# A change to a kernel

A Trainium2 kernel in Tile. Each change is traced through the code before it is run; then its result is given, and at the end why.

## The inputs

From the reference program:

~~~python
D_MODEL = 1024
BATCH = 1
SEQ = 512
DEPTH = 1
SSM_GROUP_CH = 16
SSM_WIDTH = D_MODEL // 2
SSM_GROUPS = SSM_WIDTH // SSM_GROUP_CH
SSM_STATE = 64
DT_MIN = 1e-3
DT_MAX = 1e-1
GMLP_WIDTH = D_MODEL // 2
GMLP_HEADS = 8
GMLP_HEAD_DIM = GMLP_WIDTH // GMLP_HEADS
CHUNK = 128
PROJ_WIDTH = SSM_WIDTH + 2 * GMLP_WIDTH + 2 * D_MODEL
N_EXPERTS = 32
TOP_K = 4
D_EXPERT = D_MODEL
SWIGLU_LIMIT = 7.0
SWIGLU_ALPHA = 1.702
ROUTE_BLOCK = 128
N_MOD = 6
EPS = 1e-6
kernel_name = 'hybrid_s5_gmlp_moe_block'
_first_inputs = setup_inputs
_narrow_inputs = setup_inputs
~~~

The reference program's inputs, by name, type and shape:

~~~text
x: float32 [1, 512, 1024]
c: float32 [1, 1024]
ada_w: float32 [1, 1024, 6144]
ada_b: float32 [1, 6144]
norm1_g: float32 [1, 1024]
w_in: float32 [1, 1024, 3584]
ssm_a_re: float32 [1, 32, 64]
ssm_a_im: float32 [1, 32, 64]
ssm_log_dt: float32 [1, 32]
ssm_b_re: float32 [1, 32, 64, 16]
ssm_b_im: float32 [1, 32, 64, 16]
ssm_c_re: float32 [1, 32, 16, 64]
ssm_c_im: float32 [1, 32, 16, 64]
ssm_d: float32 [1, 512]
ssm_glu_w: float32 [1, 512, 512]
ssm_glu_b: float32 [1, 512]
w_branch_a: float32 [1, 512, 1024]
gmlp_ln_g: float32 [1, 512]
gmlp_ln_b: float32 [1, 512]
gmlp_ws: float32 [1, 8, 128, 128]
gmlp_bs: float32 [1, 8, 128]
w_branch_b: float32 [1, 512, 1024]
w_out: float32 [1, 1024, 1024]
norm2_g: float32 [1, 1024]
router_w: float32 [1, 1024, 32]
router_b: float32 [1, 32]
moe_w_in: float32 [1, 32, 1024, 2048]
moe_b_in: float32 [1, 32, 2048]
moe_w_out: float32 [1, 32, 1024, 1024]
moe_b_out: float32 [1, 32, 1024]
final_g: float32 [1024]
~~~

## The kernel

This version passes the check below. Parts that the changes do not touch are left out, as marked.

~~~python
import math
from contextlib import ExitStack, nullcontext
import concourse.bass as bass
import concourse.tile as tile
from concourse import mybir
from concourse.bass import ds
from concourse._compat import with_exitstack
F32 = mybir.dt.float32
F32R = mybir.dt.float32r
BF16 = mybir.dt.bfloat16
I32 = mybir.dt.int32
U32 = mybir.dt.uint32
AF = mybir.ActivationFunctionType
OP = mybir.AluOpType
MAGIC = 12582912.0
TWO_PI_A = 6.28125
TWO_PI_B = 0.0019350051879882812
TWO_PI_C = 2.0 * math.pi - TWO_PI_A - TWO_PI_B
INV_TWO_PI = 1.0 / (2.0 * math.pi)
LN2_A = 0.693359375
LN2_B = math.log(2.0) - LN2_A
EPS = 1e-6
RSQRT_MAGIC = 1597463007.0
S, D = 512, 1024
NE, TOPK, DE = 32, 4, 1024
SLOT = 32
NBMAX = S // SLOT
LIMIT, ALPHA = 7.0, 1.702
def dap(src, offset, dims):
    return bass.AP(tensor=src.tensor, offset=src.offset + offset, ap=dims)
@with_exitstack
def tile_hybrid_block(ctx: ExitStack, tc: tile.TileContext, x, c, ada_w, ada_b, norm1_g, w_in,
# ... lines 33 to 38 left out
    PS = bass.MemoryType.PSUM
    const = ctx.enter_context(tc.tile_pool(name="const", bufs=1))
    big = ctx.enter_context(tc.tile_pool(name="big", bufs=nh))
    dram = ctx.enter_context(tc.tile_pool(name="dram", bufs=1, space=bass.MemoryType.DRAM))
    front = ExitStack()
    sm = front.enter_context(tc.tile_pool(name="sm", bufs=1))
    sst = ExitStack()
    ssm = sst.enter_context(tc.tile_pool(name="ssm", bufs=1, side="right"))
    wst = ExitStack()
    wsp = wst.enter_context(tc.tile_pool(name="wsp", bufs=3))
    psg = front.enter_context(tc.tile_pool(name="psg", bufs=4, space=PS))
    psm = front.enter_context(tc.tile_pool(name="psm", bufs=4, space=PS))
    def H(shape, dt=F32, name="h"):
        return big.tile(shape, dt, tag="H", name=name)
    def G():
        return psg.tile([128, 512], F32, tag="g", name="g")
    def M():
        return psm.tile([128, 512], F32, tag="m", name="m")
    def dump(name, ap):
        if dbg is not None and name in dbg:
            gp.dma_start(dbg[name], ap)
    jp = sm.tile([128, 128], I32, name="jp")
    gp.iota(jp, pattern=[[1, 128]], base=0, channel_multiplier=-1)
    ident = const.tile([128, 128], F32, name="ident")
    v.tensor_scalar(ident, jp, 0.0, None, op0=OP.is_equal)
    halfpi = const.tile([128, 1], F32, name="halfpi")
    v.memset(halfpi, math.pi / 2)
    iota_c = sm.tile([128, 128], F32, name="iota_c")
    gp.iota(iota_c, pattern=[[1, 128]], base=0, channel_multiplier=0,
            allow_small_or_imprecise_dtypes=True)
    ET = mybir.EngineType
# ... lines 70 to 72 left out
    rt, sml = ssm.tile([128, 128], F32, name="rt"), ssm.tile([128, 34], F32, name="sml")
    rows, cR = sm.tile([64, 128], F32, name="rows"), sm.tile([8, 128], F32, name="cR")
# ... lines 75 to 85 left out
    def quarter_rows(src, offset):
        t = wsp.tile([128, 256], F32, tag="rb", bufs=3, name="rb")
        gp.dma_start(t, dap(src, offset, [[256, 4], [0, 32], [1, 256]]))
        return t
    def ada_load(vec):
        t = []
        for kk in range(4):
            w = H([128, 2, 1024], name="adaw")
            sy.dma_start(w, dap(ada_w, 2 * kk * 128 * 6144 + vec * 1024,
                                [[6144, 128], [128 * 6144, 2], [1, 1024]]))
            t.append(w)
        return t
    def wload(src, width, k0, col, n=4):
        w = H([128, 4, 512], name="wraw")
        for k in range(0, 4, n):
            sy.dma_start(w[:, k:k + n],
                         dap(src, (k0 + k) * 128 * width + col, [[width, 128], [128 * width, n], [1, 512]]))
        return w
    def wloads(src, width, K, col):
        return [wload(src, width, k0, col) for k0 in range(0, K, 4)]
# ... lines 106 to 131 left out
    def rsqrt_steps(dst, ms, pool, n):
        t = pool.tile([128, n], F32, tag="rs_t", bufs=2, name="rs_t")
        u = pool.tile([128, n], F32, tag="rs_u", bufs=2, name="rs_u")
        yield v.tensor_scalar(t, ms, EPS, None, op0=OP.add)
        yield v.tensor_scalar(dst.bitcast(I32), t.bitcast(I32), -0.5, RSQRT_MAGIC, op0=OP.mult, op1=OP.add)
        for _ in range(3):
            yield v.tensor_mul(u, dst, dst)
            yield v.tensor_mul(u, u, t)
            yield v.tensor_scalar(u, u, -0.5, 1.5, op0=OP.mult, op1=OP.add)
            yield v.tensor_mul(dst, dst, u)
    def rsqrt_of(dst, ms, pool, n):
        for _ in rsqrt_steps(dst, ms, pool, n):
            pass
    def split(dst_hi, dst_lo, src, lo=v):
        sc.activation(dst_hi, src, AF.Copy)
        lo.tensor_sub(dst_lo, src, dst_hi)
    later = []
    class Later:
        def __init__(self, engine):
            self.engine = engine
        def __getattr__(self, op):
            return lambda *a, **k: later.append(lambda: getattr(self.engine, op)(*a, **k))
    lv, ls = Later(v), Later(sc)
    def later_run(n):
        for f in later[:n]:
            f()
        del later[:n]
    def tt(shape, name):
        return ssm.tile([128] + list(shape), F32, name=name)
# ... lines 161 to 166 left out
    cT = sm.tile([128, 8], F32, name="cT")
    sc.activation(cT, cps[:, 0:8], AF.Silu)
    vecs = sm.tile([128, 36], F32, name="vecs")
    b0_c, b1_c, g1_c = vecs[:, 0:8], vecs[:, 8:16], vecs[:, 16:24]
    glu_bc, bs_c = vecs[:, 24:28], vecs[:, 28:36]
    are, aim = cols[:, 0:16], cols[:, 16:32]
# ... lines 173 to 187 left out
    ki = ssm.tile([128, 16], I32, name="ki")
# ... lines 189 to 194 left out
    def reduce_angle(dst, src, kt):
        lv.tensor_scalar(kt, src, INV_TWO_PI, MAGIC, op0=OP.mult, op1=OP.add)
        lv.tensor_scalar(kt, kt, MAGIC, None, op0=OP.subtract)
        lv.scalar_tensor_tensor(dst, kt, -TWO_PI_A, src, op0=OP.mult, op1=OP.add)
        lv.scalar_tensor_tensor(dst, kt, -TWO_PI_B, dst, op0=OP.mult, op1=OP.add)
        lv.scalar_tensor_tensor(dst, kt, -TWO_PI_C, dst, op0=OP.mult, op1=OP.add)
        lv.tensor_scalar(dst, dst, -math.pi, math.pi, op0=OP.max, op1=OP.min)
# ... lines 202 to 218 left out
    LB = tt([2, 4, 16], "LB")
    LC = tt([2, 4, 16], "LC")
# ... lines 221 to 224 left out
    def cmul(dr, di, ar, ai, br, bi, p, q):
        lv.tensor_mul(p, ar, br)
        lv.tensor_mul(q, ai, bi)
        lv.tensor_sub(dr, p, q)
        lv.tensor_mul(p, ar, bi)
        lv.tensor_mul(q, ai, br)
        lv.tensor_add(di, p, q)
# ... lines 232 to 254 left out
    CB = tt([2, 4, 16], "CB")
# ... lines 256 to 269 left out
    ssq8, ssq = sm.tile([128, 2, 4], F32, name="ssq8"), sm.tile([128, 4], F32, name="ssq")
# ... lines 271 to 275 left out
    cTr = sm.tile([128, 8, 32], F32, name="cTr")
    ones32 = sm.tile([128, 32], F32, name="ones32")
# ... lines 278 to 281 left out
    rstd1 = sm.tile([128, 4], F32, name="rstd1")
# ... lines 283 to 291 left out
    between = []
    def between_run(n):
        for f in between[:n]:
            f()
        del between[:n]
    def ada_products(vec, w):
        ada_rows[vec] = w, quarter_rows(ada_b, 1024 * vec), quarter_rows(norm2_g, 0) if vec == 4 else None
        a = w[0][:, 0]
        between.append(lambda: v.tensor_scalar(a, a, cT[:, 0:1], None, op0=OP.mult))
        for k in range(1, 8):
            between.append(lambda k=k: v.scalar_tensor_tensor(a, w[k // 2][:, k % 2], cT[:, k:k + 1], a,
                                                              op0=OP.mult, op1=OP.add))
    def ada_sum(w):
        ps = M()
        for q in range(4):
            pe.matmul(ps[32 * q:32 * q + 32, 0:256], ones32, w[0][:, 0, 256 * q:256 * q + 256], start=True, stop=True)
        return ps
    def to_cols(row, name):
        ps = M()
        for j in range(2):
            pe.transpose(ps[:, 128 * j:128 * j + 128], row[:, 128 * j:128 * j + 128], ident)
        col = const.tile([128, 8], F32, name=name)
        v.tensor_copy(col.rearrange("p (q j) -> p q j", j=2),
                      ps[:, 0:256].rearrange("p (j q r) -> p q j r", j=2, q=4)[:, :, :, 0])
        return col
    splits, split_done = [], [0]
    def product(acts, channel_major, evac, raws, lo=gp):
        P = dict(acts=acts, cm=channel_major, evac=evac, ws={}, base=len(splits), n=len(acts) // 2)
        for kp in range(P["n"]):
            splits.append((P, kp, raws[kp // 2][:, 2 * (kp % 2):2 * (kp % 2) + 2, :], lo))
        return P
    def split_to(n):
        for P, kp, raw, lo in splits[split_done[0]:n]:
            whi = wsp.tile([128, 2, 512], F32R, tag="whi", name="whi")
            wlo = wsp.tile([128, 2, 512], F32R, tag="wlo", name="wlo")
            split(whi, wlo, raw, lo)
            P["ws"][kp] = (whi, wlo)
        split_done[0] = max(split_done[0], min(n, len(splits)))
# ... lines 330 to 344 left out
    def step(P, kp, ahead=2, bank=G):
        if kp == 0:
            P["ps"] = [bank() for _ in range(4)]
        split_to(P["base"] + kp + 1 + ahead)
        for m in range(4):
            block(P, kp, m)
    def steps(P, ahead=2, bank=G):
        for kp in range(P["n"]):
            step(P, kp, ahead, bank)
    def expand(dre, dim, coef, xre, xim, tmp, k0, neg):
        def cc(i):
            return coef[:, i, :, k0:k0 + 4].rearrange("p t k -> p k t").unsqueeze(3).to_broadcast([128, 4, 4, 16])
        def xx(a_):
            return a_[:, k0:k0 + 4].unsqueeze(2).to_broadcast([128, 4, 4, 16])
        re, im, p, q = [tmp[:, n].rearrange("p (k t h) -> p k t h", k=4, t=4) for n in range(4)]
# ... lines 360 to 372 left out
    def operators_b(qd):
        expand(Be[qd][0], Be[qd][1], CB, bre, bim, ex[qd][:, 1], 4 * qd, False)
    def transposed_b(qd):
        for a_ in range(2):
            ps = M()
            for j in range(4):
                pe.transpose(ps[:, 128 * j:128 * j + 128], Be[qd][a_][:, j], ident)
            sc.activation(BT[a_][:, 4 * qd:4 * qd + 4].rearrange("p a b -> p (a b)"), ps, AF.Copy)
    def t2(shape=(128, 512), name="t2"):
        return wsp.tile(list(shape), F32, tag="t2", bufs=2, name=name)
# ... lines 383 to 385 left out
    us = dram.tile([512, 4, 128], F32, name="us")
    zs = dram.tile([128, 16, 128], F32, name="zs")
    uT = []
    def evac_u(m, ps):
        if m == 0:
            uT.append(H([128, 4, 4, 128], name="uT"))
        sc.activation(uT[0][:, m], ps.rearrange("p (c t) -> p t c", t=4), AF.Copy)
        if m % 2:
            nc.scalar.dma_start(us[128 * m - 128:128 * m + 128].rearrange("(m p) t c -> p m t c", p=128),
                                uT[0][:, m - 1:m + 1])
    pu = product(hT, True, evac_u, raw_in[0])
# ... lines 397 to 399 left out
    a1, sh1 = sm.tile([128, 8], F32, name="a1"), sm.tile([128, 8], F32, name="sh1")
# ... lines 401 to 422 left out
    def h_in(k):
        hps[k] = ps = M()
        for i in range(4):
            pe.transpose(ps[:, 128 * i:128 * i + 128], xt[i // 2][:, i % 2, 128 * k:128 * k + 128], ident)
    def h_low():
        if low[0]:
            v.tensor_sub(*low[0])
        low[0] = None
    def h_out(k):
        h32 = t2(name="h32")
        v.tensor_scalar(h32, hps[k], a1[:, k:k + 1], sh1[:, k:k + 1], op0=OP.mult, op1=OP.add)
        sc.activation(hT[k][0], h32, AF.Copy)
        h_low()
        low[0] = (hT[k][1], h32, hT[k][0])
# ... lines 437 to 470 left out
        for a_ in range(2):
            gp.memset(Be[qd][a_], 0.0)
    BT = [H([128, 16, 128], name="BT") for _ in range(2)]
# ... lines 474 to 510 left out
    CC = [H([128, 16, 128], name="CC") for _ in range(2)]
    IM = H([128, 16, 4, 32], name="IM")
# ... lines 513 to 545 left out
    U = H([128, 16, 128], name="U")
    for t in range(4):
        sy.dma_start(U[32 * t:32 * t + 32], dap(us, 128 * t, [[512, 32], [32 * 512, 16], [1, 128]]))
    pidx = ssm.tile([128, 4], F32, name="pidx")
    pi = sm.tile([128, 2], I32, name="pi")
# ... lines 551 to 575 left out
    def scan_in(qd):
        k0 = 4 * qd
        vps = []
        for a in range(2):
            ps = M()
            for j in range(4):
                pe.matmul(ps[:, 128 * j:128 * j + 128], BT[a][:, k0 + j], U[:, k0 + j], start=True, stop=True)
            vps.append(ps)
        cq, sq = [a[:, k0:k0 + 4].rearrange("p a b -> p (a b)") for a in (ct, st)]
        wk = H([128, 4, 512], name="wk")
# ... lines 586 to 596 left out
        ss = wsp.tile([128, 2, 4, 129], F32, tag="ss", bufs=1, name="ss")
# ... lines 598 to 609 left out
    def scan_out(qd):
        k0, ss = 4 * qd, state[qd]
        ps = M()
        for j in range(4):
            o = ps[:, 128 * j:128 * j + 128]
            pe.matmul(o, IM[:, k0 + j].rearrange("p a b -> p (a b)"), U[:, k0 + j], start=True, stop=False)
            pe.matmul(o, CC[0][:, k0 + j], ss[:, 0, j, 0:128], start=False, stop=False)
            pe.matmul(o, CC[1][:, k0 + j], ss[:, 1, j, 0:128], start=False, stop=True)
        zq = U[:, k0:k0 + 4]
        sc.activation(zq.rearrange("p a b -> p (a b)"), ps, AF.Gelu_apprx_tanh)
        nc.scalar.dma_start(zs[:, k0:k0 + 4], zq)
    sig = {}
    def gate(g, half, raws, lo=gp):
        sig[g, half] = t = H([128, 4, 512], name="sig")
        return product(hT, True, lambda m, ps, t=t: sc.activation(t[:, m], ps, AF.Sigmoid), raws, lo)
    scan_in(0)
    step(pgv, 0)
# ... lines 627 to 646 left out
    rows4 = dram.tile([4, 1024], F32, name="rows4")
    ada_rows = {}
    def ada_row(vec, r):
        between_run(8)
        w, rv, g2_ = ada_rows[vec]
        ps = ada_sum(w)
        if vec == 4:
            v.scalar_tensor_tensor(rv, ps[:, 0:256], 1.0, rv, op0=OP.add, op1=OP.add)
            v.tensor_mul(rv, rv, g2_)
        else:
            v.tensor_add(rv, ps[:, 0:256], rv)
        gp.dma_start(dap(rows4, 1024 * r, [[256, 4], [1, 256]]), rv[0:128:32, :])
        return rv
# ... lines 660 to 667 left out
    bst, mv = sm.tile([128, 4, 6], F32, name="bst"), sm.tile([128, 4, 2], F32, name="mv")
# ... lines 669 to 672 left out
    rstdv = sm.tile([128, 4], F32, name="rstdv")
# ... lines 674 to 689 left out
    for hh in range(4):
        ps = M()
        for j in range(2):
            hd = 2 * hh + j
            hs = slice(64 * hd, 64 * hd + 64)
            o = ps[:, 256 * j:256 * j + 256].rearrange("p (n c) -> p n c", n=4)
            pe.matmul(o, wsr[:, 1, hd], gv[:, :, hs], start=True, stop=True)
            v.scalar_tensor_tensor(gu[:, :, hs], o, bs_c[:, hd:hd + 1], gu[:, :, hs], op0=OP.add, op1=OP.mult)
    step(pg01, 3)
# ... lines 699 to 713 left out
    step(pg10, 2)
    raw_b.append(wloads(w_branch_b, 1024, 4, 512))
    def branch_b(half):
        t = sig[1, half]
        return product(umT, True, lambda m, ps: v.tensor_mul(t[:, m], ps, t[:, m]), raw_b[half])
    pb = [branch_b(0)]
    step(pg10, 3)
# ... lines 721 to 730 left out
    def evac_glu(m, ps):
        t = t2(name="gs")
        sc.activation(t, ps, AF.Sigmoid, bias=glu_bc[:, m:m + 1])
        v.tensor_mul(zt[:, m], t, zt[:, m])
        sc.activation(ahi[:, m], zt[:, m], AF.Copy)
        if low[0]:
            v.tensor_sub(*low[0])
        low[0] = (alo[:, m], zt[:, m], ahi[:, m])
        if m == 3:
            v.tensor_sub(*low[0])
            low[0] = None
# ... lines 742 to 761 left out
    sh2r = ada_row(3, 2)
    pglu = product([(zhi[:, k], zlo[:, k]) for k in range(4)], True, evac_glu, raw_glu)
    pb.append(branch_b(1))
    ada5 = ada_load(5)
    ada_products(5, ada5)
# ... lines 767 to 770 left out
    aT = [(ahi[:, k], alo[:, k]) for k in range(4)]
    pa = [product(aT, True, evac_a(half), raw_a[half], v) for half in range(2)]
    sst.close()
    mc = ctx.enter_context(tc.tile_pool(name="mc", bufs=1, side="right", reuse_waits="tile"))
# ... lines 775 to 785 left out
    qsel = mc.tile([128, 3, 128], F32, bufs=1, name="qsel")
    esel = mc.tile([128, 16], F32, bufs=1, name="esel")
    si = H([128, 4, 128], I32, name="si")
    sf = H([128, 4, 128], name="sf")
    gp.iota(si[:, 0], pattern=[[1, 4], [0, 32]], base=0, channel_multiplier=0)
# ... lines 791 to 805 left out
    acc = dram.tile([S + 64, 1024], F32, name="acc")
    hrow = dram.tile([S, 1024], F32, name="hrow")
    acc4, acc2 = acc.rearrange("t (q d) -> (t q) d", q=4), acc.rearrange("t (q d) -> (t q) d", q=2)
    hrow4, hrow2 = hrow.rearrange("t (q d) -> (t q) d", q=4), hrow.rearrange("t (q d) -> (t q) d", q=2)
    rc = mc.tile([128, 576], F32, name="rc")
# ... lines 811 to 824 left out
    def scale_columns(half):
        for t in raw_o[half]:
            gp.tensor_mul(t, t, g1[:, 512 * half:512 * half + 512].unsqueeze(1).to_broadcast([128, 4, 512]))
    scale_columns(0)
    x2 = []
    for i in range(2):
        t = H([128, 2, 1024], name="x2")
        sy.dma_start(t, dap(x, i * 256 * 1024, [[1024, 128], [128 * 1024, 2], [1, 1024]]))
        x2.append(t)
    step(pa[0], 0)
    cps = M()
# ... lines 836 to 840 left out
    cps = M()
    pe.matmul(cps[:, 0:32], one_row, rb, start=True, stop=True)
    v.tensor_copy(lbias, cps[:, 0:32])
    raw_o.append(wloads(w_out, 1024, 8, 512))
    scale_columns(1)
    W = {}
    def weight_loads():
        for e in range(n_exp):
            W[e] = ([], [])
            for k in range(8):
                t = H([128, 2, 1024], name="wi")
                nc.sync.dma_start(t, dap(moe_w_in, (e * 1024 + 128 * k) * 2048, [[2048, 128], [1, 2048]]))
                W[e][0].append(t)
                yield
            for k in range(4):
                t = H([128, 2, 1024], name="wo")
                nc.sync.dma_start(t, dap(moe_w_out, (e * 1024 + 256 * k) * 1024,
                                         [[1024, 128], [128 * 1024, 2], [1, 1024]]))
                W[e][1].append(t)
                yield
    loads, loaded = weight_loads(), [0]
    def prefetch(upto_):
        while loaded[0] < upto_ and next(loads, 1) is None:
            loaded[0] += 1
    gate2q = mc.tile([128, 256], F32, bufs=1, name="gate2q")
    gate2h = mc.tile([128, 512], F32, bufs=1, name="gate2h")
    for q in range(4):
        nc.scalar.dma_start(gate2q[32 * q:32 * q + 32], dap(rows4, 3072 + 256 * q, [[0, 32], [1, 256]]))
    for q in range(2):
        nc.scalar.dma_start(gate2h[64 * q:64 * q + 64], dap(rows4, 3072 + 512 * q, [[0, 64], [1, 512]]))
    po = [product(mT, False, lambda m, ps, half=half: after_out(half, m, ps), raw_o[half], v) for half in range(2)]
    steps(pa[1], 2, M)
    step(po[0], 0)
    step(po[0], 1)
    tri = sm.tile([128, 128], BF16, name="tri")
    v.tensor_scalar(tri, jp, 0.0, None, op0=OP.is_gt)
    ones = sm.tile([128, 128], BF16, name="ones")
    v.memset(ones, 1.0)
    pidf = sm.tile([128, 3], F32, name="pidf")
    pii = sm.tile([128, 2], I32, name="pii")
# ... lines 881 to 885 left out
    offs = mc.tile([128, 4], F32, name="offs")
# ... lines 887 to 892 left out
    reps = mc.tile([128, 5, 128], F32R, name="reps")
    v.tensor_copy(reps[:, 0].rearrange("p (a b) -> p a b", a=2), ident[:, 0:64].unsqueeze(1).to_broadcast([128, 2, 64]))
    for j in range(4):
        v.tensor_copy(reps[:, 1 + j].rearrange("p (a b) -> p a b", a=4),
                      ident[:, 32 * j:32 * j + 32].unsqueeze(1).to_broadcast([128, 4, 32]))
    rep64, rep32 = [reps[:, 0]], [reps[:, 1 + j] for j in range(4)]
    tok4 = sm.tile([128, 4], F32, name="tok4")
    for i in range(4):
        v.tensor_scalar(tok4[:, i:i + 1], ptok, float(128 * i + 1), None, op0=OP.add)
    hx = wsp.tile([128, 2, 4, 129], F32, tag="ss", bufs=1, name="hx").rearrange("p a b c -> p (a b c)")
    ssq2, rstd2 = sm.tile([128, 2, 4], F32, name="ssq2"), sm.tile([128, 4], F32, name="rstd2")
    lg = sm.tile([128, 4, 32], F32, name="lg")
    lps = {}
    m8, i8 = sm.tile([128, 4, 8], F32, name="m8"), sm.tile([128, 4, 8], U32, name="i8")
    wts, wsum, negm = [sm.tile([128, 4, n], F32, name=m) for n, m in ((4, "wts"), (1, "wsum"), (1, "negm"))]
    mk = hx[:, 512:768].bitcast(BF16).rearrange("p (i k e) -> p i k e", i=4, k=4)
    pos = mc.tile([128, 16], F32, name="pos")
# ... lines 910 to 913 left out
    pos2 = mc.tile([128, 16], F32, name="pos2")
    gp.tensor_copy(iota_l, iota_c)
    def transposes(i, j):
        xx = x2[i // 2][:, i % 2, 512 * j:512 * j + 512]
        ps = M()
        for k in range(4):
            pe.transpose(ps[:, 128 * k:128 * k + 128], xx[:, 128 * k:128 * k + 128], ident)
        xT = wsp.tile([128, 512], F32, tag="t2", bufs=2, name="xT")
        sc.activation(xT, ps, AF.Copy)
        return xT
    def logits(i, j, xT):
        ps = M()
        if j:
            pe.matmul(ps[:, 0:32], ident, lg[:, i], start=True, stop=False)
        for k in range(4):
            pe.matmul(ps[:, 0:32], xT[:, 128 * k:128 * k + 128], rw[:, 4 * j + k], start=(j == k == 0), stop=(k == 3))
        if j:
            lps[i] = ps[:, 0:32]
        else:
            sc.activation(lg[:, i], ps[:, 0:32], AF.Copy)
    def after_out(half, m, ps):
        xx = x2[m // 2][:, m % 2]
        hs = slice(512 * half, 512 * half + 512)
        v.tensor_add(xx[:, hs], ps, xx[:, hs])
        sc.activation(hx[:, 0:512], xx[:, hs], AF.Square, scale=1.0 / 32.0, accum_out=ssq2[:, half, m:m + 1])
        if half:
            nc.sync.dma_start(acc[128 * m:128 * m + 128], xx)
            prefetch(pf[m + 1])
    def norm(i):
        y = rstd2[:, i:i + 1]
        t, u = [sm.tile([128, 1], F32, tag=n, bufs=2, name=n) for n in ("rs1", "rs2")]
        yield v.tensor_scalar(t, ssq2[:, 0, i:i + 1], ssq2[:, 1, i:i + 1], EPS, op0=OP.add, op1=OP.add)
        yield v.tensor_scalar(y.bitcast(I32), t.bitcast(I32), -0.5, RSQRT_MAGIC, op0=OP.mult, op1=OP.add)
        yield v.tensor_scalar(t, t, -0.5, None, op0=OP.mult)
        for _ in range(3):
            yield v.tensor_scalar(u, y, y, t, op0=OP.mult, op1=OP.mult)
            yield v.scalar_tensor_tensor(y, u, 1.5, y, op0=OP.add, op1=OP.mult)
    def choose(i):
        y, ns = rstd2[:, i:i + 1], slice(4 * i, 4 * i + 4)
        yield v.scalar_tensor_tensor(lg[:, i], lps[i], y, lbias, op0=OP.mult, op1=OP.add)
        yield v.max(m8[:, i], lg[:, i])
        yield v.max_index(i8[:, i], m8[:, i], lg[:, i])
        yield v.tensor_tensor(mk[:, i], i8[:, i, 0:4].unsqueeze(2).to_broadcast([128, 4, 32]), i32, op=OP.is_equal)
        sc.activation(negm[:, i], m8[:, i, 0:1], AF.Copy, scale=-1.0)
        sc.activation(wts[:, i], m8[:, i, 0:4], AF.Exp, bias=negm[:, i], accum_out=wsum[:, i])
        sc.activation(rv[:, ns, 0], mk[:, i], AF.Copy, scale=tok4[:, i:i + 1])
    def scaled(i):
        xx = x2[i // 2][:, i % 2]
        h2 = xx if i < 3 else H([128, 1024], name="h2")
        sc.activation(h2, xx, AF.Copy, scale=rstd2[:, i:i + 1])
        nc.scalar.dma_start(hrow[128 * i:128 * i + 128], h2)
    def placed_from(i):
        pps = M()
        for j in range(i):
            for k in range(4):
                pe.matmul(pps[:, 0:32], ones, mk[:, j, k], start=(j == k == 0), stop=False)
        return pps
    def placed(i, pps):
        for k in range(4):
            pe.matmul(pps[:, 0:32], tri, mk[:, i, k], start=(i == k == 0), stop=(k == 3))
    def weights(i):
        ns = slice(4 * i, 4 * i + 4)
        yield v.reciprocal(wsum[:, i], wsum[:, i])
        yield v.tensor_scalar(wts[:, i], wts[:, i], wsum[:, i], None, op0=OP.mult)
        yield v.tensor_copy(w2[:, ns, 0], wts[:, i])
        yield v.tensor_sub(w2[:, ns, 1], wts[:, i], w2[:, ns, 0].bitcast(F32))
        yield v.tensor_mul(rv[:, ns, 1:3], mk[:, i].unsqueeze(2).to_broadcast([128, 4, 2, 32]),
                           w2[:, ns].bitcast(F32).unsqueeze(3).to_broadcast([128, 4, 2, 32]))
    def one_hots(p_, n, i):
        ns = slice(4 * i, 4 * i + 4)
        return v.tensor_tensor(oh[:, ns, 0:n], iota_l[:, 0:n].unsqueeze(1).to_broadcast([128, 4, n]),
                               p_[:, ns].unsqueeze(2).to_broadcast([128, 4, n]), op=OP.is_equal)
    def positions(i, pps):
        ns = slice(4 * i, 4 * i + 4)
        yield v.tensor_mul(pps_e, mk[:, i], pps[:, 0:32].unsqueeze(1).to_broadcast([128, 4, 32]))
        yield v.reduce_sum(pos[:, ns], pps_e, axis=mybir.AxisListType.X)
        yield one_hots(pos, 64, i)
    def later_hots(ch):
        v.tensor_scalar(pos2, pos, float(64 - 128 * ch), None, op0=OP.add)
        for i in range(4):
            one_hots(pos2, 128, i)
    def spread(t, n, i):
        for k in range(4 * i, 4 * i + 4):
            pe.matmul(t[0:n, 0:96], oh[:, k, 0:n], rv[:, k].rearrange("p a e -> p (a e)"),
                      start=(k == 0), stop=(k == 15))
    def chain(*gens):
        for g in gens:
            yield from g
    def in_turn(*gens):
        gens = list(gens)
        while gens:
            gens = [g for g in gens if next(g, in_turn) is not in_turn]
    step(po[0], 2)
    step(po[0], 3)
    prefetch(pf[0])
    xT, pps = {}, {}
    rv = H([128, 16, 3, 32], F32R, name="rx")
    oh = H([128, 16, 128], F32R, name="oh")
    slot_ps = M()
    po[1]["ps"] = [G() for _ in range(4)]
    for kp, m in [(0, m) for m in range(4)] + [(kp, m) for m in range(4) for kp in range(1, 4)]:
        split_to(len(splits) - 3 + (m if kp == 0 else 3))
        if (kp, m) == (3, 3):
            spread(slot_ps, 64, 0)
            in_turn(choose(2), positions(1, pps[1]))
        block(po[1], kp, m)
        if kp == 0:
            xT[m, 0] = transposes(m, 0)
            if m:
                logits(m - 1, 0, xT[m - 1, 0])
        elif kp == 1:
            if m == 0:
                logits(3, 0, xT[3, 0])
            else:
                xT[m - 1, 1] = transposes(m - 1, 1)
                scaled(m - 1)
        elif kp == 2 and m:
            logits(m - 1, 1, xT[m - 1, 1])
            if m > 1:
                pps[m - 2] = placed_from(m - 2)
                placed(m - 2, pps[m - 2])
        elif kp == 3 and m < 3:
            in_turn(*([chain(choose(m - 1), weights(m - 1))] if m else []), norm(m),
                    *([positions(m - 2, pps[m - 2])] if m > 1 else []))
    xT[3, 1] = transposes(3, 1)
    pps[2] = placed_from(2)
    placed(2, pps[2])
    in_turn(norm(3), chain(positions(2, pps[2]), weights(2)))
    logits(3, 1, xT[3, 1])
    spread(slot_ps, 64, 1)
    spread(slot_ps, 64, 2)
    pps[3] = placed_from(3)
    in_turn(choose(3))
    scaled(3)
    placed(3, pps[3])
    in_turn(weights(3), positions(3, pps[3]))
    spread(slot_ps, 64, 3)
    wst.close()
    rt = ctx.enter_context(tc.tile_pool(name="rt", bufs=1, side="right", reuse_waits="tile"))
    tab0, tabp = [rt.tile([128, 1, 32, 3], I32, name=m) for m in ("tab0", "tabp")]
    tab1 = rt.tile([128, 4, 32, 3], I32, name="tab1")
    tabl = dram.tile([18, 128, 96], I32, name="tabl")
    nbt = rt.tile([1, 33], I32, name="nbt")
    nbf = sm.tile([1, 33], F32, name="nbf")
    def tables(t, n, reps, tab, mul, o, ps_, tile_):
        N = tab.shape[1]
        r = tile_("slt")[0:n]
        sc.activation(r, t[0:n, 0:96], AF.Copy)
        ps = ps_()
        for b, rep in enumerate(reps):
            pe.matmul(ps[:, 96 * b:96 * b + 96], rep[0:n], r, start=True, stop=True)
        pv = ps[:, 0:96 * N].rearrange("p (n v e) -> p n v e", n=N, v=3)
        iv, em = [tile_(n).rearrange("p (n e) -> p n e", e=32)[:, 0:N] for n in ("iv", "em")]
        v.tensor_scalar(em, pv[:, :, 0], 0.0, None, op0=OP.is_equal)
        v.tensor_scalar(iv, pv[:, :, 0], mul, offs[:, o:o + 1], op0=OP.mult, op1=OP.add)
        v.scalar_tensor_tensor(tab[:, :, :, 0], em, 8192.0, iv, op0=OP.mult, op1=OP.add)
        v.scalar_tensor_tensor(tab[:, :, :, 1], em, offs[:, o + 1:o + 2], iv, op0=OP.mult, op1=OP.add)
        w_ = tab[:, :, :, 2].bitcast(F32)
        sc.activation(w_, pv[:, :, 1], AF.Copy)
        v.tensor_add(w_, w_, pv[:, :, 2])
    def front_tile(n):
        return sm.tile([128, 96], F32R, name=n) if n == "slt" else sm.tile([128, 64], F32, name=n)
    tables(slot_ps, 64, rep64, tab0, 2.0, 2, M, front_tile)
    cps = M()
    for j in range(4):
        for k in range(4):
            pe.matmul(cps[:, 0:32], ones, mk[:, j, k], start=(j == k == 0), stop=(j == k == 3))
    v.tensor_scalar(nbf[:, 0:32], cps[0:1, 0:32], 1.0 / SLOT, (SLOT - 1) / (2.0 * SLOT), op0=OP.mult, op1=OP.add)
    v.tensor_scalar(nbf[:, 0:32], nbf[:, 0:32], MAGIC, MAGIC, op0=OP.add, op1=OP.subtract)
    v.reduce_max(nbf[:, 32:33], nbf[:, 0:32], axis=mybir.AxisListType.X)
    v.tensor_copy(nbt, nbf)
    later_hots(1)
    ordered.__exit__(None, None, None)
    xab = [rt.tile([128, 512], F32, name=f"xab{a}") for a in range(2)]
    xce = [rt.tile([128, 768], F32, name=f"xce{a}") for a in range(2)]
    gp.memset(xab[0], 0.0)
    if upto < 3:
        front.close()
        return
    front.close()
    mo = ctx.enter_context(tc.tile_pool(name="mo", bufs=2, reuse_waits="tile"))
    pab = ctx.enter_context(tc.tile_pool(name="pab", bufs=1, space=PS, reuse_waits="tile"))
    pcd = ctx.enter_context(tc.tile_pool(name="pcd", bufs=3, space=PS, reuse_waits="tile"))
    pst = ctx.enter_context(tc.tile_pool(name="pst", bufs=2, space=PS, reuse_waits="tile"))
    def mo_tile(n):
        if n == "slt":
            return mo.tile([128, 256], F32, tag="yc", bufs=2, name=n)[:, 0:96].bitcast(F32R)
        return mo.tile([128, 256], F32, tag={"iv": "g", "em": "u"}[n], bufs=1, name=n)[:, 0:128]
    def PT():
        return pst.tile([128, 512], F32, tag="pt", name="pt")
    def gather(dst, rows_, idx, n):
        gp.indirect_dma_start(out=dst, out_offset=None, in_=rows_,
                              in_offset=bass.IndirectOffsetOnAxis(ap=idx, axis=0),
                              bounds_check=n * S - 1, oob_is_err=False)
    nbs = {}
    def gather_first(e):
        nbs[e] = nc.values_load(nbt[0:1, e:e + 1], min_val=0, max_val=NBMAX)
        gather(xab[e % 2], hrow2, tab0[:, 0, e, 0:1], 2)
    def gather_more(e):
        x_ = xce[e % 2]
        with tc.If(nbs[e] > 2):
            gather(x_[:, 0:512], hrow2, tabp[:, 0, e, 0:1], 2)
            with tc.If(nbs[e] > 4):
                gather(x_[:, 512:768], hrow4, tab1[:, 2, e, 0:1], 4)
    def transposed(src, n, tag, bufs, scaled=False, t=None):
        ps = PT()
        for j in range(n):
            pe.transpose(ps[:, 128 * j:128 * j + 128], src[:, 128 * j:128 * j + 128], ident)
        if t is None:
            t = mo.tile([128, 128 * n], F32, tag=tag, bufs=bufs, name=tag)
        if scaled:
            w = 16 * n
            for k in range(8):
                o = 128 * (k % n) + w * (k // n)
                sc.activation(t[:, o:o + w], ps[:, o:o + w], AF.Identity, scale=g2c[:, k:k + 1], bias=sh2c[:, k:k + 1])
        else:
            sc.activation(t, ps[:, 0:128 * n], AF.Copy)
        return t.rearrange("p (a b) -> p a b", a=n)
    def swiglu(p, act):
        g, u, sg = [mo.tile([128, 256], F32, tag=t, bufs=1, name=t) for t in ("g", "u", "s")]
        v.tensor_scalar(g, p[:, 0:256], LIMIT, None, op0=OP.min)
        sc.activation(sg, g, AF.Sigmoid, scale=ALPHA)
        v.tensor_scalar(u, p[:, 256:512], -LIMIT, LIMIT, op0=OP.max, op1=OP.min)
        v.tensor_mul(g, g, sg)
        v.scalar_tensor_tensor(act, u, 1.0, g, op0=OP.add, op1=OP.mult)
        return act
    def biased(o, s_, n, cols_, first=True):
        return pe.matmul(o, s_, bhl[:, n, cols_], start=first, stop=False)
    def acts(n, tag):
        return [mo.tile([128, 256], F32, tag=tag, bufs=n, name="act") for _ in range(n)]
    def ab_up(xT, wi, sel, n, p, between=None):
        for u in range(2):
            biased(p[u], sel[:, 1 + u], n, slice(0, 512))
        for k, u in [(k, u) for k in range(4) for u in range(2)] + [(k, u) for u in range(2) for k in range(4, 8)]:
            if between and (k, u) == (4, 0):
                between()
            for g in range(2):
                pe.matmul(p[u][64 * g:64 * g + 64, :].rearrange("p (a b) -> p a b", a=2),
                          xT[:, k % 4, 64 * (k // 4):64 * (k // 4) + 64],
                          wi[k][:, :, 512 * g + 256 * u:512 * g + 256 * u + 256], start=False, stop=(k == 7))
        return p
    def ab_down(p, aT, j, wo, ks):
        for k in ks:
            for g in range(2):
                pe.matmul(p[64 * g:64 * g + 64, :], aT[:, k % 2, 16 * (k - k % 4):16 * (k - k % 4) + 64],
                          wo[k // 2 + j][:, k % 2, 512 * g:512 * g + 512], start=False, stop=(j == 1 and k == 5))
    def ab_out(pd, aT0, aT1, wo, sel, n, row):
        for u in range(2):
            biased(pd[:, 256 * u:256 * u + 256], sel[:, 1 + u], n, slice(512, 768), u == 0)
        ab_down(pd, aT0, 0, wo, (0, 1))
        aT1 = aT1()
        ab_down(pd, aT0, 0, wo, (4, 5))
        ab_down(pd, aT1, 1, wo, (0, 1, 4, 5))
        y = mo.tile([128, 512], F32, tag="yab", bufs=2, name="yab")
        v.scalar_tensor_tensor(y, pd, row[:, 2:3].bitcast(F32), gate2h, op0=OP.mult, op1=OP.mult)
        give(y, acc2, row[:, 1:2])
    def PC():
        return pcd.tile([128, 512], F32, tag="pc", name="pc")
    def c_up(xT, wi, sel, n, act):
        p = PC()
        biased(p, sel[:, 0], n, slice(0, 512))
        N, w = xT.shape[1], 128 // (8 // xT.shape[1])
        for k in range(8):
            for g in range(4):
                pe.matmul(p[32 * g:32 * g + 32, :].rearrange("p (a b) -> p a b", a=2),
                          xT[:, k % N, w * (k // N):w * (k // N) + 32], wi[k][:, :, 256 * g:256 * g + 256],
                          start=False, stop=(k == 7))
        return swiglu(p, act)
    def c_down(aT, wo, sel, n, row):
        p = PC()
        biased(p[:, 0:256], sel[:, 0], n, slice(512, 768))
        for k in range(8):
            for g in range(4):
                pe.matmul(p[32 * g:32 * g + 32, 0:256], aT[:, k % 2, 32 * (k // 2):32 * (k // 2) + 32],
                          wo[k // 2][:, k % 2, 256 * g:256 * g + 256], start=False, stop=(k == 7))
        y = mo.tile([128, 256], F32, tag="yc", bufs=2, name="yc")
        v.scalar_tensor_tensor(y, p[:, 0:256], row[:, 2:3].bitcast(F32), gate2q, op0=OP.mult, op1=OP.mult)
        give(y, acc4, row[:, 1:2])
    def give(y, rows_, icol):
        gp.indirect_dma_start(out=rows_, out_offset=bass.IndirectOffsetOnAxis(ap=icol, axis=0),
                              in_=y, in_offset=None, compute_op=OP.add)
    def late_cols(e, ib):
        t = mo.tile([128, 3], I32, tag="lc", bufs=1, name="lc")
        gp.dma_start(t, tabl[ds(ib, 1), :, 3 * e:3 * e + 3].rearrange("o p w -> (o p) w"))
        return t
    late = dram.tile([NBMAX, 128, 256], F32, name="late")
    def of(ib):
        return late[ds(ib, 1)].rearrange("o p d -> (o p) d")
    gather_first(0)
    for t in xab[1:] + xce:
        gp.memset(t, 0.0)
    xTs = [mo.tile([128, 512], F32, bufs=1, name=f"xT{a}") for a in range(2)]
    sels = [mo.tile([128, 3, 128], F32R, bufs=1, name=f"sel{a}") for a in range(2)]
    xTl = mo.tile([128, 512], F32, bufs=1, name="xTl")
    last0 = mo.tile([128, 256], F32, bufs=1, name="last0")
    gp.memset(last0, 0.0)
    def start(e):
        if e:
            transposed(xce[e % 2][:, 0:512], 4, None, 1, True, xTl)
        transposed(xab[e % 2], 4, None, 1, True, xTs[e % 2])
        v.tensor_scalar(sels[e % 2], qsel, esel[:, e % 16:e % 16 + 1], None, op0=OP.mult)
    def later_tables(ch):
        t = PT()
        if ch > 1:
            later_hots(ch)
        for i in range(4):
            spread(t, 128, i)
        if ch == 1:
            start(0)
        tab = mo.tile([128, 512], F32, tag="yab", bufs=2, name="tl")[:, 0:384].bitcast(I32) if ch > 1 else None
        tab = tab.rearrange("p (n e w) -> p n e w", n=4, w=3) if ch > 1 else tab1
        tables(t, 128, rep32, tab, 4.0, 0, PT, mo_tile)
        if ch == 1:
            tables(t, 64, rep64, tabp, 2.0, 2, PT, mo_tile)
        gp.dma_start(tabl[4 * ch - 2:4 * ch + 2].rearrange("n p f -> p n f"), tab.rearrange("p n e w -> p n (e w)"))
    ordered = tc.manual_schedule(engines={ET.PE})
    ordered.__enter__()
    later_tables(1)
    with tc.If(nc.values_load(nbt[0:1, 32:33], min_val=0, max_val=NBMAX) > 6):
        for ch in (2, 3, 4):
            later_tables(ch)
    gather_more(0)
    gather_first(1)
    gather_more(1)
    first = dram.tile([1, 96], I32, name="first")
    nc.sync.dma_start(first, tab0[0:1].rearrange("p a e w -> p (a e w)"))
    prefetch(24)
    def expert(e):
        (wi, wo), n, nb = W[e], e // 16, nbs[e]
        x_, xT, sel = xce[e % 2], xTs[e % 2], sels[e % 2]
        xT, xL = [t.rearrange("p (a b) -> p a b", a=4) for t in (xT, xTl)]
        if e + 2 < n_exp:
            gather_first(e + 2)
            gather_more(e + 2)
        act, last = acts(2, "act"), [last0] + acts(2, "actc")
        def up_late():
            with tc.For_i(5, nb, 1) as ib:
                xl = mo.tile([128, 256], F32, tag="yc", bufs=2, name="xl")
                v.memset(xl, 0.0)
                gather(xl, hrow4, late_cols(e, ib)[:, 0:1], 4)
                al = mo.tile([128, 256], F32, tag="yc", bufs=2, name="al")
                c_up(transposed(xl, 2, "xc", 2, True), wi, sel, n, al)
                gp.dma_start(of(ib), al)
        def down_late():
            with tc.For_i(5, nb, 1) as ib:
                al = mo.tile([128, 256], F32, tag="yc", bufs=2, name="al")
                gp.dma_start(al, of(ib))
                c_down(transposed(al, 2, "ac", 3), wo, sel, n, late_cols(e, ib))
        with tc.If(nb > 2):
            if e == 0:
                transposed(x_[:, 0:512], 4, None, 1, True, xTl)
            with tc.If(nb > 3) as four:
                p = ab_up(xL, wi, sel, n, [PC(), PC()])
                for t, a_ in zip(p, last):
                    swiglu(t, a_)
                with tc.If(nb > 4):
                    c_up(transposed(x_[:, 512:768], 2, "xc", 2, True), wi, sel, n, last[2])
                    with tc.If(nb > 5):
                        up_late()
            with four.Else():
                c_up(xL, wi, sel, n, last[0])
        lT = []
        def between():
            lT.append(transposed(last[0], 2, "ac", 3))
            if e + 1 < n_exp:
                start(e + 1)
        p = ab_up(xT, wi, sel, n, [pab.tile([128, 512], F32, tag=f"pu{u}", name="pu") for u in range(2)], between)
        for t, a_ in zip(p, act):
            swiglu(t, a_)
        aT0 = transposed(act[0], 2, "aab", 2)
        with tc.If(nb > 2):
            with tc.If(nb > 3) as four:
                ab_out(PC(), lT[0], lambda: transposed(last[1], 2, "ac", 3), wo, sel, n, tabp[:, 0, e])
                with tc.If(nb > 4):
                    c_down(transposed(last[2], 2, "ac", 3), wo, sel, n, tab1[:, 2, e])
                    with tc.If(nb > 5):
                        down_late()
            with four.Else():
                c_down(lT[0], wo, sel, n, tab1[:, 0, e])
        ab_out(pab.tile([128, 512], F32, tag="pd", name="pd"), aT0, lambda: transposed(act[1], 2, "aab", 2),
               wo, sel, n, tab0[:, 0, e])
        if e + 2 < n_exp:
            prefetch(12 * (e + 3))
    for e in range(n_exp):
        expert(e)
    ordered.__exit__(None, None, None)
    ordered = tc.manual_schedule(engines={ET.DVE, ET.Activation, ET.Pool})
    ordered.__enter__()
    fg = H([128, 1024], name="fg")
    nc.sync.dma_start(fg, dap(final_g, 0, [[0, 128], [1, 1024]]))
    f16 = mo.tile([128, 4, 4], F32, bufs=1, name="fs")
# ... lines 1305 to 1308 left out
    def final_rsqrt(r):
        t, u, y = ft[:, r], fu[:, r], fr[:, r]
        yield v.tensor_scalar(t, fs[:, r], EPS, None, op0=OP.add)
        yield v.tensor_scalar(y.bitcast(I32), t.bitcast(I32), -0.5, RSQRT_MAGIC, op0=OP.mult, op1=OP.add)
        yield v.tensor_scalar(t, t, -0.5, None, op0=OP.mult)
        for _ in range(3):
            yield v.tensor_mul(u, y, y)
            yield v.tensor_mul(u, u, t)
            yield v.scalar_tensor_tensor(y, u, 1.5, y, op0=OP.add, op1=OP.mult)
    sq = mo.tile([128, 1024], BF16, tag="g", bufs=1, name="sq")
    def final_square(i):
        sc.activation(sq, fin[i][:, 0], AF.Square, scale=1.0 / 32.0, accum_out=fs[:, i:i + 1])
    def final_mul(i, eng=v, lo=0, hi=1024):
        eng.tensor_mul(fin[i][:, 1, lo:hi], fin[i][:, 0, lo:hi], fg[:, lo:hi])
    def final_out(i, lo=0, hi=1024, eng=None):
        o, r = fin[i][:, 1, lo:hi], fr[:, i:i + 1]
        if eng is sc:
            sc.activation(o, o, AF.Copy, scale=r)
        else:
            v.tensor_scalar(o, o, r, None, op0=OP.mult)
    def final_store(i):
        nc.sync.dma_start(dap(out, i * 128 * 1024, [[1024, 128], [1, 1024]]), fin[i][:, 1])
# ... lines 1331 to 1335 left out
    final_mul(3, gp)
    for _ in zip(range(4), r0):
        pass
    final_mul(1)
# ... lines 1340 to 1350 left out
_INS = ['x', 'c', 'ada_w', 'ada_b', 'norm1_g', 'w_in', 'ssm_a_re', 'ssm_a_im', 'ssm_log_dt',
# ... lines 1352 to 1355 left out
def kernel(**inputs):
    import numpy as np
    import concourse.bacc as bacc
    from concourse.bass_utils import run_bass_kernel_spmd
    nc = bacc.Bacc("TRN2", target_bir_lowering=False, num_devices=1)
    arrays, args = {}, []
    for name in _INS:
        a = np.ascontiguousarray(inputs[name])
        arrays[f"in_{name}"] = a
        args.append(nc.dram_tensor(f"in_{name}", a.shape, mybir.dt.from_np(a.dtype),
                                   kind="ExternalInput").ap())
    args.append(nc.dram_tensor("out", (1, S, D), F32, kind="ExternalOutput").ap())
    with tile.TileContext(nc) as tc:
        tile_hybrid_block(tc, *args)
    r = run_bass_kernel_spmd(nc, [arrays], core_ids=[0])
    return r.results[0]["out"]
~~~

## The check

Each version is built for the chip and then run in the instruction-level simulator with its race detector on. The run must end, and the outputs must be finite and agree with the reference within bounds. A version can fail by a data race, a semaphore race, a deadlock, NaN or inf, wrong values, a read of memory that it has not written, or a refusal by the build. The simulator fills memory that was never written with NaN and refuses most reads of bytes that still belong to an earlier tile. Tile gives a tile its slot at its first write; tiles of one tag take their slots in the order in which the code first writes them, while other ready work may be reordered; a deadlock over slots is found when the kernel is built.

## Change 1, to the kernel above

~~~diff
--- before.py
+++ after.py
@@ -1050,7 +1050,7 @@
     spread(slot_ps, 64, 3)
     wst.close()
     rt = ctx.enter_context(tc.tile_pool(name="rt", bufs=1, side="right", reuse_waits="tile"))
-    tab0, tabp = [rt.tile([128, 1, 32, 3], I32, name=m) for m in ("tab0", "tabp")]
+    tab0, tabp, tabs = [rt.tile([128, 1, 32, 3], I32, name=m) for m in ("tab0", "tabp", "tabs")]
     tab1 = rt.tile([128, 4, 32, 3], I32, name="tab1")
     tabl = dram.tile([18, 128, 96], I32, name="tabl")
     nbt = rt.tile([1, 33], I32, name="nbt")
@@ -1082,10 +1082,11 @@
     v.tensor_scalar(nbf[:, 0:32], nbf[:, 0:32], MAGIC, MAGIC, op0=OP.add, op1=OP.subtract)
     v.reduce_max(nbf[:, 32:33], nbf[:, 0:32], axis=mybir.AxisListType.X)
     v.tensor_copy(nbt, nbf)
+    tables(slot_ps, 64, rep32[0:1], tabs, 4.0, 0, M, front_tile)
     later_hots(1)
     ordered.__exit__(None, None, None)
     xab = [rt.tile([128, 512], F32, name=f"xab{a}") for a in range(2)]
-    xce = [rt.tile([128, 768], F32, name=f"xce{a}") for a in range(2)]
+    xce = [rt.tile([128, 768], F32, name=f"xce{a}") for a in range(3)]
     gp.memset(xab[0], 0.0)
     if upto < 3:
         front.close()
@@ -1110,7 +1111,7 @@
         nbs[e] = nc.values_load(nbt[0:1, e:e + 1], min_val=0, max_val=NBMAX)
         gather(xab[e % 2], hrow2, tab0[:, 0, e, 0:1], 2)
     def gather_more(e):
-        x_ = xce[e % 2]
+        x_ = xce[e % 3]
         with tc.If(nbs[e] > 2):
             gather(x_[:, 0:512], hrow2, tabp[:, 0, e, 0:1], 2)
             with tc.If(nbs[e] > 4):
@@ -1208,8 +1209,6 @@
     last0 = mo.tile([128, 256], F32, bufs=1, name="last0")
     gp.memset(last0, 0.0)
     def start(e):
-        if e:
-            transposed(xce[e % 2][:, 0:512], 4, None, 1, True, xTl)
         transposed(xab[e % 2], 4, None, 1, True, xTs[e % 2])
         v.tensor_scalar(sels[e % 2], qsel, esel[:, e % 16:e % 16 + 1], None, op0=OP.mult)
     def later_tables(ch):
@@ -1240,7 +1239,7 @@
     prefetch(24)
     def expert(e):
         (wi, wo), n, nb = W[e], e // 16, nbs[e]
-        x_, xT, sel = xce[e % 2], xTs[e % 2], sels[e % 2]
+        x_, xT, sel = xce[e % 3], xTs[e % 2], sels[e % 2]
         xT, xL = [t.rearrange("p (a b) -> p a b", a=4) for t in (xT, xTl)]
         if e + 2 < n_exp:
             gather_first(e + 2)
@@ -1252,46 +1251,51 @@
                 v.memset(xl, 0.0)
                 gather(xl, hrow4, late_cols(e, ib)[:, 0:1], 4)
                 al = mo.tile([128, 256], F32, tag="yc", bufs=2, name="al")
-                c_up(transposed(xl, 2, "xc", 2, True), wi, sel, n, al)
+                c_up(transposed(xl, 2, "xc", 1, True), wi, sel, n, al)
                 gp.dma_start(of(ib), al)
         def down_late():
             with tc.For_i(5, nb, 1) as ib:
                 al = mo.tile([128, 256], F32, tag="yc", bufs=2, name="al")
                 gp.dma_start(al, of(ib))
-                c_down(transposed(al, 2, "ac", 3), wo, sel, n, late_cols(e, ib))
-        with tc.If(nb > 2):
-            if e == 0:
-                transposed(x_[:, 0:512], 4, None, 1, True, xTl)
-            with tc.If(nb > 3) as four:
-                p = ab_up(xL, wi, sel, n, [PC(), PC()])
-                for t, a_ in zip(p, last):
-                    swiglu(t, a_)
-                with tc.If(nb > 4):
-                    c_up(transposed(x_[:, 512:768], 2, "xc", 2, True), wi, sel, n, last[2])
-                    with tc.If(nb > 5):
-                        up_late()
-            with four.Else():
-                c_up(xL, wi, sel, n, last[0])
+                c_down(transposed(al, 2, "ac", 2), wo, sel, n, late_cols(e, ib))
         lT = []
         def between():
-            lT.append(transposed(last[0], 2, "ac", 3))
+            lT.append(transposed(last[0], 2, "ac", 2))
             if e + 1 < n_exp:
                 start(e + 1)
-        p = ab_up(xT, wi, sel, n, [pab.tile([128, 512], F32, tag=f"pu{u}", name="pu") for u in range(2)], between)
-        for t, a_ in zip(p, act):
-            swiglu(t, a_)
-        aT0 = transposed(act[0], 2, "aab", 2)
-        with tc.If(nb > 2):
-            with tc.If(nb > 3) as four:
-                ab_out(PC(), lT[0], lambda: transposed(last[1], 2, "ac", 3), wo, sel, n, tabp[:, 0, e])
-                with tc.If(nb > 4):
-                    c_down(transposed(last[2], 2, "ac", 3), wo, sel, n, tab1[:, 2, e])
-                    with tc.If(nb > 5):
-                        down_late()
-            with four.Else():
-                c_down(lT[0], wo, sel, n, tab1[:, 0, e])
-        ab_out(pab.tile([128, 512], F32, tag="pd", name="pd"), aT0, lambda: transposed(act[1], 2, "aab", 2),
-               wo, sel, n, tab0[:, 0, e])
+        with tc.If(nb > 1) as two:
+            with tc.If(nb > 2):
+                transposed(x_[:, 0:512], 4, None, 1, True, xTl)
+                with tc.If(nb > 3) as four:
+                    p = ab_up(xL, wi, sel, n, [PC(), PC()])
+                    for t, a_ in zip(p, last):
+                        swiglu(t, a_)
+                    with tc.If(nb > 4):
+                        c_up(transposed(x_[:, 512:768], 2, "xc", 1, True), wi, sel, n, last[2])
+                        with tc.If(nb > 5):
+                            up_late()
+                with four.Else():
+                    c_up(xL, wi, sel, n, last[0])
+            p = ab_up(xT, wi, sel, n, [pab.tile([128, 512], F32, tag=f"pu{u}", name="pu") for u in range(2)], between)
+            for t, a_ in zip(p, act):
+                swiglu(t, a_)
+            aT0 = transposed(act[0], 2, "aab", 2)
+            with tc.If(nb > 2):
+                with tc.If(nb > 3) as four:
+                    ab_out(PC(), lT[0], lambda: transposed(last[1], 2, "ac", 2), wo, sel, n, tabp[:, 0, e])
+                    with tc.If(nb > 4):
+                        c_down(transposed(last[2], 2, "ac", 2), wo, sel, n, tab1[:, 2, e])
+                        with tc.If(nb > 5):
+                            down_late()
+                with four.Else():
+                    c_down(lT[0], wo, sel, n, tab1[:, 0, e])
+            ab_out(pab.tile([128, 512], F32, tag="pd", name="pd"), aT0, lambda: transposed(act[1], 2, "aab", 2),
+                   wo, sel, n, tab0[:, 0, e])
+        with two.Else():
+            c_up(xT, wi, sel, n, act[0])
+            if e + 1 < n_exp:
+                start(e + 1)
+            c_down(transposed(act[0], 2, "aab", 2), wo, sel, n, tabs[:, 0, e])
         if e + 2 < n_exp:
             prefetch(12 * (e + 3))
     for e in range(n_exp):
~~~

### Trace

1. The diff, hunk by hunk.
 - `tabs`: a new [128,1,32,3] I32 tile in `rt`, 384 bytes per partition.
 - New call `tables(slot_ps, 64, rep32[0:1], tabs, 4.0, 0, M, front_tile)` after `nbt`: an `M` bank, sm tags `slt`, `iv`, `em`, and `offs` columns 0 and 1.
 - `xce` grows from two to three tiles of 3072 bytes; `gather_more` and `expert` index it by `e % 3`.
 - `start(e)` no longer fills `xTl`.
 - `up_late`/`down_late`: tag `xc` goes 2 to 1, tag `ac` 3 to 2.
 - `expert`: everything goes under `tc.If(nb > 1) as two`; `xTl` is filled inside `nb > 2` for every e; a new Else runs `c_up`, `start(e + 1)`, `c_down` with `tabs`.

2. Is the new table built from live data? `slot_ps` is completed by `spread(slot_ps, 64, 3)`, whose last matmul has k = 15 and `stop`. The first `tables` only reads it, and the new read extends its life past `cps`. Live `M` banks are then `slot_ps`, `cps` and the new `ps`: 3 of 4. `slot_ps` already stays live over many other `M()` tiles, so its bank is not needed by rotation. No PE write reaches it after the last spread, and its release now follows the second ACT read.

3. Operands: `r = slt[0:64]`, F32R [64,96]; `rep[0:64]` is `reps[0:64, 1]`, which copies `ident[:, 0:32]` four times. Rows 32..63 of it are zero, so output partition 32g+s takes slot s, s = 0..31. Output columns 0..95 sit in one bank. `N = 1`; `iv`, `em` are [128,64] viewed as 2x32 and cut to 1, matching `pv[:, :, 0]`. DVE reads one PSUM tensor per instruction. `offs[:, 0:1]` and `offs[:, 1:2]` are what the multiplier-4.0 call for `tab1` uses. Their fill is in lines left out, just after the `offs` tile and before this call; the `offs` tile lives in `mc`. The operands are legal.

4. Could reusing `slt`, `iv`, `em` with one buffer jam? The second `slt` is written by ACT after the PE matmul of the first call; the second `iv`/`em` follow the DVE reads of the first. All those readers come earlier in code order and none waits for the second call. No cycle.

5. Is one block equal to `nb <= 1`? `nbf = round(count/32 + 31/64)`. Count 0: 0.484 to 0. Count 1: 0.516 to 1. Count 32: 1.484 to 1. Count 33: 1.516 to 2. So the Else gets counts 0..32, and positions are 0-based (`tri` is strictly greater). Slots 0..31 hold every token.

6. Does `xTs` have the layout `c_up` wants? `transposed(xab, 4, ..., scaled)` has w = 64 and writes feature block k at `128*(k%4) + 64*(k//4)`. `c_up`: N = 4, w = 128 // 2 = 64, slice `xT[:, k%4, 64*(k//4) : +32]`. For k = 0: columns 0..31 of block 0; k = 5: block 1, columns 64..95; k = 7: block 3, columns 64..95. These are slots 0..31 of the right features. The xL call at nb = 3 uses the same form. The result lands at partition 32g+s, and `transposed(act[0], 2)` gives [128,2,128], which `c_down` slices as `32*(k//2)`. `tabs[:, 0, e]` is [128,3] with quarter indices for `acc4`, matching partition 32g+s.

7. Empty slots: a zero token gives the gather index 8192 + iv, but here gathers still use `tab0`. `xab` holds zeros or older finite rows there. The scatter uses `em*offs1 + iv`, the same dummy rows as `tab1`, and weight 0. For count 0 only dummy rows get zeros. Finite, no damage. Real tokens in one expert have distinct rows, so indices in one scatter do not repeat among them; the dummy offsets are in the left-out lines and shared with `tab1`.

8. `xce` by three. Expert 0: `gather_more(2)` writes `xce[2]`; `x_` is `xce[0]`. Expert 1: writes `xce[0]` for 3, reads `xce[1]`; expert 0's transpose read `xce[0]` earlier in code. Expert 15: writes 17 % 3 = 2, reads 0. Expert 29: writes 31 % 3 = 1, reads 2; experts 30 and 31 gather nothing and read 0 and 1. The buffer being filled is never the one being read. `for t in xab[1:] + xce` zeroes all three before `gather_more(0)`, so columns 512:768 are never NaN.

9. `xTl`: now written only in `nb > 2`, and read only in that block by `ab_up(xL...)` or `c_up(xL...)`. Every read follows its own expert's write. With one buffer, expert e's ACT copies wait for expert e-1's matmuls, which lie earlier.

10. `start(e+1)` runs in both arms: in `between()` when nb > 1, in the Else otherwise. `xTs[1]` and `sels[1]` are thus written on each path before expert 1. They are first written in an If arm; `xTl` in the kernel before was likewise first written in an If. `start(e+1)` reads `xab[(e+1)%2]`, while `gather_first(e+2)` fills `xab[e%2]`, read in the previous expert. Disjoint.

11. Tag `ac` with two slots. `lT[0]` is written before `tc.If(nb > 2)` and is read in `ab_out` and also in `four.Else()`, inside it, so it holds a slot through the nb > 3 arm. `transposed(last[1])` takes the second; `ab_down(..., (0,1,4,5))` is its last reader. `transposed(last[2])` reuses that slot, then `c_down` frees it, then `down_late` takes it. At most two are live. Would a strict rotation hand `last[2]` the slot of `lT[0]`? In the kernel before, three slots and four tiles would have met that at `down_late` with `lT[0]` equally live; slots come from those free, so it closes. PE order puts each reader of the tiles of `last[1]` and `last[2]` before the next transpose.

12. Tag `xc` with one: the nb > 4 tile is consumed by its `c_up` before `up_late` allocates; each loop trip consumes its own. `aab`: `aT0`, `aT1`, then the Else's tile, after both are read. `pcd` has three banks; the Else uses two in turn. `act[0]` is written in both arms and read in the same arm. `biased` with start covers all 128 partitions of the columns used, up to 512 in `c_up` and 256 in `c_down`, before the unstarted matmuls, so no stale bits are added onto.

13. `last[0]` as `last0` is zeroed and read by `between()` at nb = 2, still defined. `two.Else()` directly follows its If. `prefetch` stays outside, after all readers of W in both arms.

14. Space: `rt` grows by 384 + 3072 = 3456 bytes; `mo` shrinks by 1024 + 1024 = 2048. Net +1408 bytes in the expert phase; in the front phase `wsp` is already closed. The total cannot be formed since `nh` and other tiles are left out.

15. Weighing: the riskiest new access is `transposed(last[2], 2, "ac", 2)` while `lT[0]` is still held; it closes because `ab_down(pd, aT1, 1, wo, (0, 1, 4, 5))` releases the other slot first. `xce` reuse closes by `e % 3`. What remains is the unsummed 1408 bytes and first writes in an arm. The forecast is that the check is met.

Verdict before the run: it passes the check (chance of passing: 83 in 100).

### Result

The version deadlocked.

~~~text
DeadlockException: Deadlock detected!
Tile ac_3943 (needed by I-3939, BassTileConditionalBlock from kernel.py::1286) is waiting for a slot of tag 'ac' (without tag= or offset=, a tile's tag is its name) of pool 'mo' (bufs=2); only 1 of that tag's slots is held (by ac_3855), but this control-flow block can't start until as many are free as its body uses.
If the tiles on a line above must be live at the same time, raise bufs= for their tag or give some of them another tag.
  line 1372, in kernel: with tile.TileContext(nc) as tc:
~~~

## Trying a fix

The message has the block at line 1286 waiting for tag `ac`, `bufs=2`, with one slot held by ac_3855. Counting from the diff, line 1286 is `with tc.If(nb > 4):` in the down pass. ac_3855 is `lT[0]`, written before `tc.If(nb > 2)` and read inside it. The block contains two `ac` tiles, that of `last[2]` (ac_3943) and that of `down_late`, and must find slots for its body before it starts. Reading them one after another, as step 11 does, does not help: two are asked, one is free. Lowering `ac` from 3 to 2 set this off. The repair can keep that block off the slots beside `lT[0]`. Tag `xc` has the same [128, 256] F32 shape and is idle there; a third `ac` slot would cost 1024 bytes.

~~~diff
--- before.py
+++ after.py
@@ -1258,5 +1258,5 @@
                 al = mo.tile([128, 256], F32, tag="yc", bufs=2, name="al")
                 gp.dma_start(al, of(ib))
-                c_down(transposed(al, 2, "ac", 2), wo, sel, n, late_cols(e, ib))
+                c_down(transposed(al, 2, "xc", 1), wo, sel, n, late_cols(e, ib))
         lT = []
         def between():
@@ -1285,5 +1285,5 @@
                     ab_out(PC(), lT[0], lambda: transposed(last[1], 2, "ac", 2), wo, sel, n, tabp[:, 0, e])
                     with tc.If(nb > 4):
-                        c_down(transposed(last[2], 2, "ac", 2), wo, sel, n, tab1[:, 2, e])
+                        c_down(transposed(last[2], 2, "xc", 1), wo, sel, n, tab1[:, 2, e])
                         with tc.If(nb > 5):
                             down_late()
~~~

Only `lT[0]` and the tile of `last[1]` now share the two `ac` slots. The down block repeats the `xc` pattern of the up block, one tile and then a loop on one slot, which comes earlier in PE order and was not reported. No bytes are added. The risks are that the one `xc` slot is refused after all, that the unsummed 1408 bytes do not fit, or that another block fails behind this one. Chance of passing: 73 in 100.

The patched version passed the check.

The pass confirms that the build finds slots once the tiles of `last[2]` and `down_late` leave tag `ac`; the patched version was not run on a chip. The patch cures the fault for the check and keeps the change's slot counts. It gives up separate slots for the up and down passes, which now share the one of `xc`. Keeping a third `ac` slot would be another place to mend. The two hunks were not tested apart.

## Why change 1 failed

The rule comes from the message: a control-flow block waits until as many slots of a tag are free as its body uses. That this demand can exceed one although the body's tiles are used one after another, the second of them in a nested block, is inferred from the demand here: one of two slots was free and did not suffice. `lT[0]` is written before `tc.If(nb > 2)` and read inside it, in both arms of `tc.If(nb > 3)`, and the message shows it still held at this block. Before the change, three slots left two free beside it. How the builder arrives at a demand of two is not printed. It is not simply the number of tiles in the body: the up block with `nb > 4` holds two `xc` tiles and passes on one slot.

On a chip. The build stops while the instructions are being ordered, so no program exists and nothing reaches a chip.

The trace in hindsight. Step 11 went wrong. It visited the right tag and the right tiles, and asked whether `lT[0]` would block `last[2]`. It then closed with "At most two are live" and "slots come from those free, so it closes". That counted lifetimes along a straight line of code. It assumed without checking that a control-flow block takes its slots one at a time, as its body reaches them. Its comparison with the kernel before leaned on the third slot, the very one the change removed.

The printed code showed the risk: a tile written before the If and read in both arms, two more allocations of its tag inside the inner block, and a tag cut from 3 to 2.

Step 15 named this access as the riskiest, but repeated the lifetime argument. Step 12 applied the same one to `xc`; its result stands, since the patched version keeps `xc` at one slot, with no `xc` tile held across either block.

To carry over. When a change lowers `bufs` of a tag used inside `tc.If` blocks, look for each block at the tiles of that tag held across it and at the slots that its body, nested blocks included, may ask for at its start. Where a tile is held across the block, do not assume that the body will make do with the slots left over because its tiles are live one after another; where none is held, one slot can serve several such tiles, as `xc` shows. A tile read in both arms stays held throughout the first; keep it on a tag that the blocks inside that arm do not exhaust, or keep the slot.
